# A change to a kernel

A Trainium2 kernel in raw Bass. Each change is traced through the code before it is run; then its result is given, and at the end why.

## The inputs

From the reference program:

~~~python
D_MODEL = 1024
BATCH = 1
SEQ = 512
DEPTH = 2
DEC_BATCH = 8
DEC_SEQ = 16
PAST_LEN = 512
CHUNK = 64
MIX_WIDTH = D_MODEL
RET_HEADS = 4
RET_HEAD_DIM = 64
RET_WIDTH = RET_HEADS * RET_HEAD_DIM
FOX_HEADS = 8
FOX_HEAD_DIM = 64
FOX_WIDTH = FOX_HEADS * FOX_HEAD_DIM
CONV_DIM = MIX_WIDTH - RET_WIDTH - FOX_WIDTH
CONV_W = 3
FFN_CONV_W = 3
D_FF = 256 * ((8 * D_MODEL // 3 + 255) // 256)
FOX_QBLOCK = 128
ROPE_BASE = 10000.0
NORM_EPS = 1e-6
PROJ_SIZES = (RET_WIDTH,) * 4 + (FOX_WIDTH,) * 3 + (FOX_HEADS,) + (CONV_DIM,) * 3
PROJ_DIM = sum(PROJ_SIZES)
kernel_name = "hybrid_streaming_retention_fox_conv"
_drawn_inputs = setup_inputs
def setup_inputs(seed: int = 0) -> dict:
    key = jax.random.key(seed)
    ks = jax.random.split(key, 24)
    f32 = jnp.float32
    nrm = lambda k, shape, sc: jax.random.normal(k, shape, f32) * sc
    return {
        "x_prompt": nrm(ks[0], (BATCH, SEQ, D_MODEL), 1.0),
        "x_sample": nrm(ks[1], (DEC_BATCH, DEC_SEQ, D_MODEL), 1.0),
        "cache_fox_k": nrm(ks[2], (DEPTH, DEC_BATCH, PAST_LEN, FOX_HEADS, FOX_HEAD_DIM), 1.0),
        "cache_fox_v": nrm(ks[3], (DEPTH, DEC_BATCH, PAST_LEN, FOX_HEADS, FOX_HEAD_DIM), 1.0),
        "cache_fox_logf": jax.nn.log_sigmoid(jax.random.uniform(ks[4], (DEPTH, DEC_BATCH, PAST_LEN, FOX_HEADS), f32, 1.0, 6.0)),
        "state_ret": nrm(ks[5], (DEPTH, DEC_BATCH, RET_HEADS, RET_HEAD_DIM, RET_HEAD_DIM), 0.3),
        "state_conv": nrm(ks[6], (DEPTH, DEC_BATCH, CONV_W - 1, CONV_DIM), 1.0),
        "state_ffn_conv": nrm(ks[7], (DEPTH, DEC_BATCH, FFN_CONV_W - 1, D_FF), 1.0),
        "norm_mix": 1.0 + nrm(ks[8], (DEPTH, D_MODEL), 0.02),
        "w_in": nrm(ks[9], (DEPTH, D_MODEL, PROJ_DIM), D_MODEL ** -0.5),
        "ret_gn_gain": 1.0 + nrm(ks[10], (DEPTH, RET_WIDTH), 0.02),
        "fox_q_gain": 1.0 + nrm(ks[11], (DEPTH, FOX_HEADS, FOX_HEAD_DIM), 0.02),
        "fox_k_gain": 1.0 + nrm(ks[12], (DEPTH, FOX_HEADS, FOX_HEAD_DIM), 0.02),
        "fox_f_bias": jax.random.uniform(ks[13], (DEPTH, FOX_HEADS), f32, 1.0, 6.0),
        "conv_w": nrm(ks[14], (DEPTH, CONV_W, CONV_DIM), CONV_W ** -0.5),
        "w_out": nrm(ks[15], (DEPTH, MIX_WIDTH, D_MODEL), MIX_WIDTH ** -0.5),
        "norm_ffn": 1.0 + nrm(ks[16], (DEPTH, D_MODEL), 0.02),
        "w_gate": nrm(ks[17], (DEPTH, D_MODEL, D_FF), D_MODEL ** -0.5),
        "w_up": nrm(ks[18], (DEPTH, D_MODEL, D_FF), D_MODEL ** -0.5),
        "ffn_conv_w": nrm(ks[19], (DEPTH, FFN_CONV_W, D_FF), FFN_CONV_W ** -0.5),
        "w_down": nrm(ks[20], (DEPTH, D_FF, D_MODEL), D_FF ** -0.5),
    }
def setup_inputs(seed=0):
    import zlib
    import numpy as np
    out = dict(_drawn_inputs(seed))
    spreads = {}
    factors = {'ret_gn_gain': 6.532, 'fox_q_gain': 8.0, 'fox_k_gain': 2.873}
    for name, (base, spread) in spreads.items():
        noise = np.random.default_rng([zlib.crc32(name.encode()), seed]).standard_normal(out[name].shape)
        drawn = base * np.exp(spread * noise) if base else spread * noise
        out[name] = __import__('jax').numpy.asarray(drawn.astype(out[name].dtype))
    for name, factor in factors.items():
        out[name] = (out[name] * factor).astype(out[name].dtype)
    return out
~~~

## The kernel

This version passes the check below. Parts that the changes do not touch are left out, as marked.

~~~python
from contextlib import ExitStack
import numpy as np
import concourse.bass as bass
from concourse import mybir
F32 = mybir.dt.float32
F32R = mybir.dt.float32r
BF16 = mybir.dt.bfloat16
ACT = mybir.ActivationFunctionType
ALU = mybir.AluOpType
X = mybir.AxisListType.X
P = 128
D = 1024
KT = D // P
SEQ, NB, NS, PAST = 512, 8, 16, 512
NTOK = SEQ + NB * NS
TT = NTOK // P
TP = SEQ // P
TS = TP
# ... lines 19 to 27 left out
HALF = NTOK // 2
PADDED = 2 + SEQ + NB * (NS + 2)
NY = PADDED - 2
# ... lines 31 to 34 left out
SLOTS = 3
FL, CC, CH, CB, WO, G0 = 4, 22, 24, 26, 28, 36
# ... lines 37 to 40 left out
assert SLABS % SLOTS == 0 and 6 % SLOTS == 0
# ... lines 42 to 48 left out
def tables():
# ... lines 50 to 56 left out
    pos = np.stack([t * P + p for t in range(TP)] + [PAST + p % NS], 1)
# ... lines 58 to 60 left out
    left = np.stack([SEQ - 1 - (t * P + p) for t in range(TP)] + [NS - 1 - p % NS], 1)
# ... lines 62 to 85 left out
class Banks:
# ... lines 87 to 106 left out
        bank, before, per = self.jobs[key]
# ... lines 108 to 111 left out
    def wait_room(self, eng, key, l, it=None):
        eng.wait_ge(self.free[self.bank(key)], self.count(key, l, it))
    def wait_full_before(self, eng, key, l, it=None):
        eng.wait_ge(self.full[self.bank(key)], self.count(key, l, it) - 1)
    def wait_full(self, eng, key, l, it=None):
        eng.wait_ge(self.full[self.bank(key)], self.count(key, l, it))
    def wait_taken(self, eng, key, l, it=None):
        eng.wait_ge(self.free[self.bank(key)], self.count(key, l, it) + 1)
    def wait_all_taken(self, eng, keys, l):
        last = {self.bank(key): key for key in sorted(keys, key=lambda key: self.jobs[key][1])}
        for key in last.values():
            self.wait_taken(eng, key, l)
# ... lines 124 to 127 left out
def ret_units():
    return [(h, jb) for h in range(RH) for jb in range(TP)]
def fox_units():
    return [(h, qb) for h in range(FH) for qb in range(TP)]
# ... lines 132 to 144 left out
def plan_banks(banks):
# ... lines 146 to 173 left out
    j("rso", 2)
# ... lines 175 to 183 left out
    for n, k in enumerate(("cc_", "ch_", "cb_")):
# ... lines 185 to 215 left out
def build(nc, a):
    with ExitStack() as ctx:
# ... lines 218 to 222 left out
        B = Banks([sem(f"full{i}") for i in range(8)], [sem(f"free{i}") for i in range(8)])
# ... lines 224 to 235 left out
        def region(*groups):
            start, ends, out = top[0], [], []
            for g in groups:
                o = start
                for name, shape, dt in g:
                    t, o = at(name, shape, dt, o)
                    out.append(t)
                ends.append(o)
            top[0] = max(ends)
            return out
# ... lines 246 to 249 left out
        maskb = own("maskb", [P, (2 + NB) * P], BF16)
        raw = own("raw", [P, SLOTS, 1024])
        whi = own("whi", [P, SLOTS, 1024], F32R)
        wlo = own("wlo", [P, SLOTS, 1024], F32R)
        x = own("x", [P, TT, D])
        hhi = own("hhi", [P, KT, NTOK], F32R)
        hlo = own("hlo", [P, KT, NTOK], F32R)
# ... lines 257 to 262 left out
        lfx = own("lfx", [P, TP, 40])
# ... lines 264 to 270 left out
        ftap = own("ftap", [P, 2, 3])
        (fqg, fkg, gng, qbd) = region(
            [("fqg", [P, FW], F32), ("fkg", [P, FW], F32), ("gng", [P, RW], F32)],
            [("qbd", [P, 2, 640], F32)])
        (gains, os_, ncc) = region(
            [("gains", [P, D], F32)],
            [("os", [P, 4, P], F32), ("ncc", [P, PAST], F32R)])
        eb = own("eb", [P, 2, P], F32R)
        (fqT, fkT, fv, guhi, gulo, gact) = region(
            [("fqT", [P, 4, NTOK], F32), ("fkT", [P, 4, NTOK], F32), ("fv", [P, TT, FW], F32)],
            [("guhi", [P, 2, NTOK], F32R), ("gulo", [P, 2, NTOK], F32R), ("gact", [P, 2, NY], F32)])
        gs = own("gs", [P, TT, RW])
        (rT, kw, rv, decp, decs, s0, kb, kT, vb, rows, gpad, gu, _, lrows) = region(
            [("rT", [P, 4, NTOK], F32), ("kw", [P, TT, RW], F32), ("rv", [P, TT, RW], F32),
             ("decp", [P, RH, SEQ], F32), ("decs", [P, RH, P], F32), ("s0", [P, 2, NB * HD], F32)],
            [("kb", [P, 4, FW], F32), ("kT", [P, 4, PAST], F32), ("vb", [P, 2, 4, FW], F32)],
            [("rows", [NTAP, CW + DFF], F32)],
            [("gpad", [P, 2, PADDED], F32), ("gu", [P, 2, NTOK], F32), ("gap", [P, 512], F32),
             ("lrows", [NLAST, CW + DFF], F32)])
        (upad, ccs, flr, gnd, gnsq, lc, lcd, lexp, nct) = region(
            [("upad", [P, 2, PADDED], F32), ("ccs", [P, 2, NTOK], F32)],
            [("flr", [FH, NTOK], F32)],
            [("gnd", [P, TT * RH, HD], F32), ("gnsq", [P, TT * RH, HD], F32)],
            [("lc", [P, 4, 64], F32), ("lcd", [P, 4, 2, 64], F32), ("lexp", [P, P], F32),
             ("nct", [P, 512], F32R)])
        (xn, tA, n2, n1, ptr, vm, rso, qw, oc, ycv, pf, pTf, ps, pTs) = region(
            [("xn", [P, 2, D], F32)],
            [("tA", [P, 2, 512], F32), ("n2", [P, 2, 512], F32), ("n1", [P, 512], F32)],
            [("ptr", [P, 3, 512], F32), ("vm", [P, 2, 512], F32), ("rso", [P, 2 * P], F32),
             ("qw", [P, 2, P], F32)],
            [("oc", [P, 2, NTOK], F32), ("ycv", [P, 2, NY], F32)],
            [("pf", [P, 3, 512], F32), ("pTf", [P, 2, 512], F32)],
            [("ps", [P, 2, 640], F32), ("pTs", [P, 2, 640], F32)])
        SS, VAR, RS = 0, 8, 16
        FSS, FVAR, FRS = (32, 176), (80, 224), (128, 272)
        GS, GM, GQ, GV, GR = 320, 340, 360, 380, 400
        NM, RSUM, REC = 420, 452, 484
        SB = 516
        def col(c, n=1, rows_=P):
            return small[0:rows_, c:c + n]
        consts_in = sem("consts_in")
        masks_in = sem("masks_in")
        x_in = [sem(f"x_in{t}") for t in range(TT)]
        y_stored = sem("y_stored")
        pool_const = sem("pool_const")
        sel_ready = sem("sel_ready")
        raw_in = [sem(f"raw_in{i}") for i in range(SLOTS)]
        hi_split = sem("hi_split")
        lo_split = sem("lo_split")
        slab_used = sem("slab_used")
        rows_in = sem("rows_in")
        gains_in = sem("gains_in")
        foxg_in = sem("foxg_in")
        lc_in = sem("lc_in")
        dec_in = sem("dec_in")
        s0_in = sem("s0_in")
        k_in = sem("k_in")
        v_in = [sem(f"v_in{i}") for i in range(2)]
# ... lines 329 to 362 left out
        cat_hi = sem("cat_hi")
        cat_lo = sem("cat_lo")
        nmax = sem("nmax")
# ... lines 366 to 385 left out
        for first, k in ((CC, "cc_"), (CH, "ch_"), (CB, "cb_")):
            mark(first, 2, (k, 1, 1))
        for n in range(2):
            mark(WO + 4 * n, 4, ("wo", n, 4))
# ... lines 390 to 394 left out
        HIS, CATS = 9, 2
        def wait_used(eng, n, l, it=None):
            if it is not None:
                j = n
                if j < 0:
                    assert j == -1
                    eng.wait_ge(B.full[B.bank(("d", "loop", 0, 1))], B.count(("d", "loop", 0, 1), l, it) - 1)
                elif j in (0, 4):
                    eng.wait_ge(slab_used, l * USED + it * 2 + (USED0 + 1 + j // 4))
                else:
                    key = {1: ("g", "loop", 1, 1), 2: ("d", "loop", 0, 4), 3: ("d", "loop", 1, 4)}[j]
                    B.wait_full(eng, key, l, it)
            elif n >= 0:
                if n in used_index:
                    eng.wait_ge(slab_used, l * USED + used_index[n] + 1)
                else:
                    B.wait_full(eng, final[n], l)
        def wait_k_stored(eng, t, l):
            half = t % 2
            eng.wait_ge(k_stored[half], l * (16 * ((TT + 1 - half) // 2)) + 16 * (t // 2 + 1))
        def slot(n):
            return n % SLOTS
        LPS = SLABS // SLOTS
        def wait_loaded(eng, n, l, it=None):
            v = l * (16 * LPS) + 16 * (n // SLOTS + 1)
            eng.wait_ge(raw_in[slot(n)], v if it is None else v + it * 32)
        def nth(n, l, it=None, more=1):
            v = l * SLABS + n + more
            return v if it is None else v + it * 6
        def width(n):
            return 4 * FH if n in (FL, FL + 1) else 1024
        parted = sem("parted")
# ... lines 427 to 442 stand in the diff
                sp.wait_ge(lo_split, nth(n, l, it, 1))
                apart(sp)
                dst = raw[:, slot(n), 0:width(n)].rearrange("p (k n) -> p k n", k=src.shape[1])
                sp.dma_start(dst, src).then_inc(raw_in[slot(n)], 16)
            def slab_src(n, l):
                w = a["w_in"]
                if n in (FL, FL + 1):
                    return w_tile(w, l, 4 * (n - FL), 4, COL_FL, FH)
                if n < CC:
                    c, i = divmod(n if n < FL else n - C0, 4)
                    return w_tile(w, l, 2 * i, 2, 512 * c, 512)
                if n < WO:
                    c, i = divmod(n - CC, 2)
                    return w_tile(w, l, 4 * i, 4, COL_CONV + CW * (1, 2, 0)[c], CW)
                if n < G0:
                    c, i = divmod(n - WO, 4)
                    return w_tile(a["w_out"], l, 2 * i, 2, 512 * c, 512)
                w, i = (a["w_gate"], n - G0) if n < G0 + 2 else (a["w_up"], n - G0 - 2)
                return w_tile(w, l, 4 * i, 4, 0, 256)
            def up_src(w, l, it, i):
                v = w[bass.ds(l, 1)].rearrange("o (k p) n -> p (o k) n", p=P)
                return v[:, 4 * i:4 * i + 4, bass.ds(it * 256 + 256, 256)]
# ... lines 465 to 476 left out
            with sp.Fori(0, DEPTH) as l:
# ... lines 478 to 519 left out
                sp.dma_start(a["p_fox_logf"][bass.ds(l, 1)].rearrange("o b (t p) h -> p (o b t) h", p=P),
                             lf[:, 0:TP, :]).then_inc(stores, 16)
# ... lines 522 to 525 left out
                for t in range(TT):
                    sp.wait_ge(fn_ready, l * (2 * TT) + TT + t + 1)
                    if t < TP:
# ... lines 529 to 531 left out
                    sp.dma_start(dst, n2[:, t % 2, :]).then_inc(k_stored[t % 2], 16)
# ... lines 533 to 535 left out
                sp.dma_start(a["p_fox_v"][bass.ds(l, 1)].rearrange("o b (t p) h d -> p (o b t) (h d)", p=P),
                             fv[:, 0:TP, :]).then_inc(stores, 16)
# ... lines 538 to 554 left out
                sp.wait_ge(cat_lo, l * CATS + CATS)
# ... lines 556 to 558 left out
                with sp.Fori(0, PAIRS - 1) as it:
                    for j in range(6):
                        src = (up_src(a["w_gate"], l, it, j) if j < 2 else down_src(l, it, j - 2) if j < 4
                               else up_src(a["w_up"], l, it, j - 4))
                        load(LOOP0 + j, l, src, it)
# ... lines 564 to 576 left out
            for t in range(TP):
# ... lines 578 to 581 left out
        def _(pool):
            for b in range(8):
                pool.sem_inc(B.free[b], 1)
            pool.sem_inc(lo_split, SLOTS)
# ... lines 586 to 601 left out
            def pads(u, ft, hist, n):
                dst = u[:, ft:ft + n, 2 + SEQ:].rearrange("p f (b s) -> p f b s", b=NB)[:, :, :, 0:2]
                for f in range(n):
                    src = hist[f]
                    yield dst[:, f], src
            with pool.Fori(0, DEPTH) as l:
# ... lines 608 to 611 left out
                for t in range(TT):
                    pool.wait_ge(rot_ready, l * TT + t + 1)
                    B.wait_full(pool, "taps", l) if t == 0 else None
                    pool.tensor_tensor(kw[:, t, :].rearrange("p (h d) -> p h d", h=RH),
                                       n2[:, t % 2, 256:512].rearrange("p (h d) -> p h d", h=RH),
# ... lines 617 to 652 left out
                def queries(b, u):
                    for par in range(2):
                        dst = qbd[64 * par:64 * par + 64, u, :].rearrange("p (c s) -> p c s", c=4)[:, :, 16 * par:16 * par + 16]
                        src = fqT[64 * par:64 * par + 64, :, SEQ:][:, :, bass.ds(b * 16, 16)]
                        pool.tensor_copy(dst, src)
# ... lines 658 to 665 left out
                B.wait_taken(pool, ("fs", FH - 1, TP - 1), l)
# ... lines 667 to 677 left out
                pool.wait_ge(cat_lo, l * CATS + CATS)
# ... lines 679 to 704 left out
        def _(act):
            split_to = [0]
            def split(n, l, it=None):
                wait_loaded(act, n, l, it)
                act.activation(whi[:, slot(n), 0:width(n)], raw[:, slot(n), 0:width(n)], ACT.Copy).then_inc(hi_split, 1)
            def upto(n, l):
                while split_to[0] <= n:
                    wait_used(act, split_to[0] - SLOTS, l)
                    split(split_to[0], l)
                    split_to[0] += 1
            def split_loop(j, l, it):
                wait_used(act, j - SLOTS, l, it)
                split(LOOP0 + j, l, it)
            def norm(which, l, splits):
                for t in range(TT + 1):
                    if t < TT:
                        act.wait_ge(x_in[t], 16)
                        act.wait_ge(x_done, l * (2 * TT) + (which * TT + TT + t + 1))
                        if t >= 2:
                            B.wait_full(act, ("hT", which, t - 2, 1), l)
                        act.activation(xn[:, t % 2, :], x[:, t, :], ACT.Square, accum_out=col(SS + t)).then_inc(sumsq, 1)
                    if t > 0:
                        for g in range(2):
                            B.wait_full(act, ("hT", which, t - 1, g), l)
                            act.activation(hhi[:, 4 * g:4 * g + 4, (t - 1) * P:t * P],
                                           bank[B.bank(("hT", which, t - 1, g))][:, :].rearrange("p (k n) -> p k n", k=4),
# ... lines 731 to 736 stand in the diff
                def evac(key, out, l, it=None, view=None):
                    B.wait_full(act, key, l, it)
                    src = bank[B.bank(key)][:, :] if view is None else view(bank[B.bank(key)])
                    act.activation(out, src, ACT.Copy).then_inc(B.free[B.bank(key)], 1)
                def quad(b):
                    return b[:, :].rearrange("p (c n) -> p c n", c=4)
                norm(0, l, {0: 1, 1: 2})
                upto(FL + 1, l)
                evac("taps", taps[:, :, :], l, view=lambda b: b[:, 0:NCT * NTAP].rearrange("p (c n) -> p c n", c=NCT))
                upto(C0 + 4, l)
                for half in range(2):
                    evac(("fl", half), flr[:, half * HALF:(half + 1) * HALF], l, view=lambda b: b[0:FH, 0:HALF])
                upto(C0 + 6, l)
                def turned(name, dst, n, l):
                    for t in range(TT):
                        evac((name, t), dst[:, :, t * P:(t + 1) * P], l, view=quad)
                        if t in (1, 3, 4) and n is not None:
                            upto(n + (1, 3, 4).index(t), l)
                turned("rt", rT, C0 + 7, l)
                for t in range(TT):
                    B.wait_full(act, ("c", 1, t), l)
                    bk = bank[B.bank(("c", 1, t))]
                    act.activation(gs[:, t, :], bk[:, 256:512], ACT.Silu).then_inc(silu_ready, 1)
                    act.activation(rv[:, t, :], bk[:, 0:256], ACT.Copy).then_inc(B.free[B.bank(("c", 1, t))], 1)
                upto(C0 + 10, l)
                evac("rst", pst[:, :, :], l, view=lambda b: b[:, 0:2 * HD].rearrange("p (c n) -> p c n", c=2))
                evac("rso", rso[:, :], l, view=lambda b: b[:, 0:2 * P])
                upto(C0 + 11, l)
# ... lines 765 to 767 left out
                act.activation(n1[:, 80:120], n1[:, 40:80], ACT.Exp, scale=-1.0).then_inc(fl_e, 1)
                act.wait_ge(fl_z, l * 2 + 2)
                act.activation(n1[:, 160:200], n1[:, 120:160], ACT.Ln).then_inc(fl_e, 1)
                for c in (2, 3):
                    k_ = C0 + 4 * c + 3
                    upto(k_ + 2, l)
                    for t in range(TT):
                        B.wait_full(act, ("c", c, t), l)
                        n_ = (c - 2) * TT + t
                        if n_ >= 2:
                            act.wait_ge(fss, l * (2 * TT) + (n_ - 1))
                        act.activation(tA[:, t % 2, :], bank[B.bank(("c", c, t))][:, :], ACT.Square).then_inc(fsq, 1)
                        if t == 1:
                            upto(k_ + 3, l)
                    turned(*(("qT", fqT) if c == 2 else ("kT", fkT)), k_ + 4, l)
                k_ = C0 + 19
                for t in range(TT):
                    evac(("c", 4, t), fv[:, t, :], l)
                    if t == 1:
                        upto(k_ + 3, l)
                act.wait_ge(oret, l + 1)
                for key, dst, r_, r0 in (("cs", ncp, 8, 32), ("cc", ncc, 64, 64)):
                    B.wait_full(act, key, l)
                    bk = bank[B.bank(key)]
                    act.activation(dst[0:r_, :], bk[0:r_, :], ACT.Copy, scale=-1.0)
                    act.activation(nct[r0:r0 + r_, :], bk[r0:r0 + r_, :], ACT.Copy, scale=-1.0).then_inc(nct_ready, 1)
                act.wait_ge(wcn_ready, l + 1)
                act.activation(ncn[0:64, :], wcn[0:64, :], ACT.Copy)
                act.activation(wcnh[64:128, :], wcn[64:128, :], ACT.Copy).then_inc(nct_ready, 1)
                upto(k_ + 4, l)
                act.wait_ge(nc_ready, l + 1)
# ... lines 799 to 807 stand in the diff
                    if n < NU:
# ... lines 809 to 814 stand in the diff
                    if 2 <= n < NU + 2:
                        h, qb = units[n - 2]
                        N = P * (qb + 1)
                        evac(("ft", h, qb), pTf[:, n % 2, 0:N], l, view=lambda b: b[:, 0:N])
                    if n >= 3:
                        h, qb = units[n - 3]
                        if h % 2 and qb == TP - 1:
                            key = ("fo", h // 2)
                            B.wait_full(act, key, l)
                            act.activation(hhi[:, 2 + h // 2, 0:SEQ], bank[B.bank(key)][:, :], ACT.Copy).then_inc(cat_hi, 1)
                for g in range(3):
                    w_ = 256 if g < 2 else P
                    B.wait_full(act, ("orT", g), l)
                    act.activation(hhi[:, 0:2, 256 * g:256 * g + w_],
                                   bank[B.bank(("orT", g))][:, :].rearrange("p (r c) -> p r c", r=2)[:, :, 0:w_],
                                   ACT.Copy).then_inc(cat_hi, 1)
                def step(tag, ahead, now, nb, it=None):
                    if ahead is not None:
                        for p_ in (0, 2):
                            evac(("kt", tag, p_), kT[:, p_, :], l, it)
                    if now is not None:
                        evac(("pt", tag, 0), pTs[:, now, 0:512], l, it)
                    if ahead is not None:
                        act.wait_ge(smax, nb)
                        o = SB + 8 * ahead
                        for key, c0, n_, acc in ((("ss", tag), 0, 512, 3), (("sn", tag), 512, P, 4)):
                            act.activation(ps[:, ahead, c0:c0 + n_], bank[B.bank(key)][:, 0:n_], ACT.Exp, bias=col(o + 2),
# ... lines 842 to 849 left out
                act.activation(hhi[:, 2:6, SEQ:], os_[:, :, :], ACT.Copy).then_inc(cat_hi, 1)
                upto(G0 + 1, l)
                norm(1, l, {1: G0 + 2})
                def gate(tag, it=None):
                    for i in range(4):
# ... lines 855 to 857 left out
                        for c0, c1, t0 in token_pieces(half):
                            src = bank[B.bank(key)][:, c0:c1]
                            if t0 is None:
                                ins = act.activation(gpad[:, ft, 2 + SEQ:].rearrange("p (b s) -> p b s", b=NB)[:, :, 2:],
                                                     src.rearrange("p (b s) -> p b s", b=NB), ACT.Copy)
                            else:
                                ins = act.activation(gpad[:, ft, 2 + t0:2 + t0 + c1 - c0], src, ACT.Copy)
# ... lines 865 to 870 left out
                upto(G0 + 4, l)
                silu(l * (2 * PAIRS))
                upto(G0 + 5, l)
                with act.Fori(0, PAIRS - 1) as it:
                    split_loop(2, l, it)
                    B.wait_room(act, ("d", "loop", 0, 1), l, it)
                    act.activation(guhi[:, :, :], gu[:, :, :], ACT.Copy).then_inc(gu_hi, 1)
# ... lines 878 to 885 left out
                act.activation(guhi[:, :, :], gu[:, :, :], ACT.Copy).then_inc(gu_hi, 1)
                for g in range(6):
                    B.wait_full(act, ("last", g), l)
                    act.activation(lrows[:, g * 512:(g + 1) * 512], bank[B.bank(("last", g))][0:NLAST, :],
                                   ACT.Copy).then_inc(B.free[B.bank(("last", g))], 1)
                B.wait_full(act, ("d", "end", 1, 4), l)
        @block.vector
        def _(dve):
# ... lines 894 to 899 left out
            def upto(n, l):
                while split_to[0] <= n:
                    split(split_to[0], l)
                    split_to[0] += 1
            def lo(out, full_, hi):
                return dve.tensor_tensor(out, full_, hi.bitcast(F32), ALU.subtract)
            def norm(which, l, splits):
                for t in range(TT + 1):
                    if t < TT:
# ... lines 909 to 911 left out
                        dve.scalar_tensor_tensor(out=xn[:, t % 2, :], in0=x[:, t, :], scalar=col(RS + t), in1=gains[:, :],
                                                 op0=ALU.mult, op1=ALU.mult).then_inc(xn_ready, 1)
                    if t > 0:
                        for g in range(2):
                            key = ("hT", which, t - 1, g)
                            dve.wait_ge(h_hi, l * (4 * TT) + which * (2 * TT) + 2 * (t - 1) + g + 1)
                            lo(hlo[:, 4 * g:4 * g + 4, (t - 1) * P:t * P],
                               bank[B.bank(key)][:, :].rearrange("p (k n) -> p k n", k=4),
                               hhi[:, 4 * g:4 * g + 4, (t - 1) * P:t * P]).then_inc(B.free[B.bank(key)], 1)
                    if t in splits:
                        upto(splits[t], l)
# ... lines 923 to 930 left out
            with dve.Fori(0, DEPTH) as l:
                split_to[0] = 0
                norm(0, l, {0: 1, 1: 2})
                upto(C0 + 5, l)
                cs = K("cs").rearrange("p (t s d) -> p t s d", t=TT, s=2)
                for t in range(TT):
# ... lines 937 to 941 left out
                    ta = tA[:, 0, :]
                    tb = tA[:, 1, :].rearrange("p (h s d) -> p h s d", h=8, s=2)
# ... lines 944 to 955 left out
                    nv = n2[:, t % 2, :].rearrange("p (h s d) -> p h s d", h=8, s=2)
                    dve.tensor_tensor(nv[:, :, 0, :], tav[:, :, 0, :], tb[:, :, 0, :], ALU.subtract)
                    dve.tensor_tensor(nv[:, :, 1, :], tav[:, :, 1, :], tb[:, :, 1, :], ALU.add).then_inc(rot_ready, 1)
                    if t in (0, 3):
                        upto(C0 + 6 + t // 3, l)
                upto(C0 + 10, l)
# ... lines 962 to 967 left out
                for n, (h, jb) in enumerate(ret_units()):
# ... lines 969 to 971 left out
                    dve.tensor_tensor(ptr[:, n % 3, 0:N], bank[B.bank(key)][:, 0:N], decp[:, h, 0:N],
                                      ALU.mult).then_inc(B.free[B.bank(key)], 1)
                dve.tensor_tensor(qw[:, :, :], rT[:, 0:2, SEQ:], K("qdec").rearrange("p (c n) -> p c n", c=2),
                                  ALU.mult).then_inc(qw_ready, 1)
                for par in range(2):
                    key = f"rss{par}"
                    B.wait_full(dve, key, l)
                    dve.tensor_tensor(ptr[:, 1, :].rearrange("p (c r n) -> p c r n", c=2, r=2)[:, :, par, :],
# ... lines 980 to 982 left out
                for h in range(RH):
# ... lines 984 to 987 left out
                    dve.tensor_tensor(vm[:, h % 2, :].rearrange("p (b e) -> p b e", b=NB),
# ... lines 989 to 991 left out
                B.wait_full(dve, "rso", l)
# ... lines 993 to 1012 left out
                upto(C0 + 11, l)
# ... lines 1014 to 1021 left out
                _, az, e, u_, lnu, d_, r_, q_, w_, o_ = (n1[:, 40 * i:40 * i + 40] for i in range(10))
# ... lines 1023 to 1044 left out
                dve.tensor_copy(lfx[:, :, 0:8], lf[:, 0:TP, :])
                dve.tensor_copy(lfx[:, :, 32:40], lf[:, 0:TP, :])
                dve.drain().then_inc(lf_ready, 1)
                for c in (2, 3):
                    i = c - 2
                    k_ = C0 + 4 * c + 3
                    upto(k_ + 2, l)
                    gain = fqg if c == 2 else fkg
                    for t in range(TT + 1):
                        if t < TT:
                            dve.wait_ge(fsq, l * (2 * TT) + i * TT + t + 1)
                            dve.tensor_reduce(col(FSS[i] + 8 * t, 8), heads(tA[:, t % 2, :]), X, ALU.add).then_inc(fss, 1)
                        if t > 0:
# ... lines 1058 to 1061 left out
                            dve.tensor_tensor(heads(n1[:, :]), heads(bank[B.bank(key)][:, :]),
# ... lines 1063 to 1074 left out
                            dve.tensor_tensor(n2[:, s_ % 2, :], n1[:, :], gain[:, :], ALU.mult).then_inc(fn_ready, 1)
                        if t == 2:
                            upto(k_ + 3, l)
# ... lines 1078 to 1081 left out
                    upto(k_ + 4, l)
                upto(C0 + 19 + 3, l)
# ... lines 1084 to 1098 left out
                lo(ncn[64:128, :], wcn[64:128, :], wcnh[64:128, :]).then_inc(nc_ready, 1)
                upto(C0 + 19 + 4, l)
                def by_batch(ap):
                    return ap.rearrange("p (b s) -> p b s", b=NB)
                def mul_bank(out_of, key, other):
                    ft, half = key[-2:]
                    for c0, c1, t0 in token_pieces(half):
                        src = bank[B.bank(key)][:, c0:c1]
                        t1 = None if t0 is None else t0 + c1 - c0
                        ins = dve.tensor_tensor(out_of(ft, t0, t1), by_batch(src) if t0 is None else src, other(ft, t0, t1),
# ... lines 1109 to 1115 left out
                def conv_out(buf):
                    return lambda ft, t0, t1: (by_batch(buf[:, ft, NY - NB * (NS + 2):NY])[:, :, 2:] if t0 is None
                                               else buf[:, ft, t0:t1])
                def conv(out, u, ft, tap):
                    ins = dve.tensor_scalar(out[:, ft, 0:NY], u[:, ft, 0:NY], tap(0), None, ALU.mult)
                    for j in (1, 2):
                        dve.drain()
                        ins = dve.scalar_tensor_tensor(out=out[:, ft, :], in0=u[:, ft, j:j + NY], scalar=tap(j),
                                                       in1=out[:, ft, :], op0=ALU.mult, op1=ALU.add)
                    return ins
                dve.wait_ge(hist_u, l + 1)
                wait_k_stored(dve, TT - 2, l)
                wait_k_stored(dve, TT - 1, l)
                for i in range(4):
                    key = ("ch_", i // 2, i % 2)
                    B.wait_full(dve, key, l)
                    B.wait_taken(dve, ("cc_", i // 2, i % 2), l)
                    mul_bank(in_padded(upad), key, plain(ccs)).then_inc(B.free[B.bank(key)], 1)
                dve.drain().then_inc(u_ready, 1)
                upto(CH + 3, l)
                B.wait_taken(dve, "taps", l)
                for ft in range(2):
                    conv(ycv, upad, ft, lambda j: taps[:, ft, 16 + j:17 + j])
                dve.drain()
                for i in range(4):
# ... lines 1141 to 1155 stand in the diff
                        m = n - 1
                        h, qb = units[m]
                        N = P * (qb + 1)
                        B.wait_taken(dve, ("fs", h, qb), l)
                        dve.reciprocal(col(REC + m), col(RSUM + m))
                        dve.drain()
                        dve.tensor_scalar(pf[:, m % 3, 0:N], pf[:, m % 3, 0:N], col(REC + m), None, ALU.mult).then_inc(pnorm, 1)
                    if n >= 4:
                        h, qb = units[n - 4]
                        if h % 2 and qb == TP - 1:
                            key = ("fo", h // 2)
                            dve.wait_ge(cat_hi, l * HIS + 2 + h // 2)
                            lo(hlo[:, 2 + h // 2, 0:SEQ], bank[B.bank(key)][:, :],
                               hhi[:, 2 + h // 2, 0:SEQ]).then_inc(B.free[B.bank(key)], 1)
                for g in range(3):
                    w_ = 256 if g < 2 else P
                    key = ("orT", g)
                    dve.wait_ge(cat_hi, l * HIS + 6 + g)
                    lo(hlo[:, 0:2, 256 * g:256 * g + w_], bank[B.bank(key)][:, :].rearrange("p (r c) -> p r c", r=2)[:, :, 0:w_],
                       hhi[:, 0:2, 256 * g:256 * g + w_]).then_inc(B.free[B.bank(key)], 1)
                def step(tag, ahead, now, b, it=None):
                    if ahead is not None:
# ... lines 1178 to 1181 left out
                    if now is not None:
                        key = ("pt", tag, 1)
                        B.wait_full(dve, key, l, it)
                        dve.tensor_copy(pTs[:, now, 512:640], bank[B.bank(key)][:, 0:P]).then_inc(B.free[B.bank(key)], 1)
                    if ahead is not None:
# ... lines 1187 to 1198 left out
                        dve.tensor_scalar(ps[:, ahead, :], ps[:, ahead, :], col(o + 6), None, ALU.mult).then_inc(snorm, 1)
                    if now is not None:
                        key = ("so", tag)
                        B.wait_full(dve, key, l, it)
                        for par in range(2):
                            src = bank[B.bank(key)][64 * par:64 * par + 64, 0:P].rearrange("p (c s) -> p c s", c=4)
                            ins = dve.tensor_copy(os_[64 * par:64 * par + 64, :, bass.ds(b * 16, 16)],
                                                  src[:, :, 16 * par:16 * par + 16])
# ... lines 1207 to 1214 left out
                dve.wait_ge(cat_hi, l * HIS + HIS)
                lo(hlo[:, 2:6, SEQ:], os_[:, :, :], hhi[:, 2:6, SEQ:]).then_inc(cat_lo, 1)
# ... lines 1217 to 1220 left out
                for c in range(2):
                    upto(WO + 4 * c + 5, l)
                    for t in range(TT):
# ... lines 1224 to 1226 left out
                        elif t == 1:
                            upto(WO + 6, l)
                norm(1, l, {1: G0 + 2})
                upto(G0 + 3, l)
# ... lines 1231 to 1244 left out
                upto(G0 + 4, l)
                gate_conv("pro", 1)
                upto(G0 + 5, l)
                with dve.Fori(0, PAIRS - 1) as it:
# ... lines 1249 to 1252 left out
                    lo(gulo[:, :, :], gu[:, :, :], guhi[:, :, :]).then_inc(gu_ready, 1)
# ... lines 1254 to 1268 left out
                lo(gulo[:, :, :], gu[:, :, :], guhi[:, :, :]).then_inc(gu_ready, 1)
# ... lines 1270 to 1274 left out
        def _(pe):
            ident = K("ident")
            identb = maskb[:, 0:P]
# ... lines 1278 to 1285 left out
            def ready(n, l, it=None):
                pe.wait_ge(lo_split, nth(n, l, it, SLOTS + 1))
# ... lines 1288 to 1306 left out
            def fm_job(n0, keys, l, it=None, parts=(0, 1)):
                for i in parts:
                    ready(n0 + i, l, it)
                    s_ = slot(n0 + i)
                    for key in keys:
# ... lines 1312 to 1315 left out
                        for k in range(4):
                            ws = slice(256 * k + P * ft, 256 * k + P * ft + P)
                            ts = slice(half * HALF, half * HALF + HALF)
                            ins = mm3(out, whi[:, s_, ws], wlo[:, s_, ws], hhi[:, 4 * i + k, ts], hlo[:, 4 * i + k, ts],
# ... lines 1320 to 1324 left out
            def transposes(key, parts, l, it=None):
# ... lines 1326 to 1328 left out
                for dst, src in parts:
                    ins = pe.transpose(dst, src, ident[0:src.shape[0], 0:src.shape[0]])
                fill(ins, key)
            def norm(which, l, after):
                for t in range(TT):
                    pe.wait_ge(xn_ready, l * (2 * TT) + which * TT + t + 1)
                    for g in range(2):
                        key = ("hT", which, t, g)
                        bk = bank[B.bank(key)]
                        transposes(key, [(bk[:, k * P:k * P + P], xn[:, t % 2, (4 * g + k) * P:(4 * g + k + 1) * P])
                                         for k in range(4)], l)
                    after(t)
            def turn(name, src, t, l):
                key = (name, t)
                bk = bank[B.bank(key)]
                transposes(key, [(bk[:, k * P:k * P + P], src[:, k * P:k * P + P]) for k in range(4)], l)
            def chunk0(i, l, tiles=range(TT)):
                tm_slab(i, i, i == 3, (hhi, hlo), 2, 2 * i, [("c", 0, t) for t in range(TT)], l, tiles=tiles)
            def chunk(c, l, name=None, ready_=None):
                for i in range(4):
                    tm_slab(C0 + 4 * c + i, i, i == 3, (hhi, hlo), 2, 2 * i, [("c", c, t) for t in range(TT)], l)
                    if name:
                        for t in TURNS.get(i, ()):
                            ready_(t)
                            turn(name, n2[:, t % 2, :], t, l)
# ... lines 1354 to 1356 left out
            with pe.Fori(0, DEPTH) as l:
# ... lines 1358 to 1369 left out
                for i in range(2):
                    ready(FL + i, l)
                    s_ = slot(FL + i)
                    for half in range(2):
# ... lines 1374 to 1376 left out
                        for k in range(4):
                            ws = slice(k * FH, k * FH + FH)
                            ts = slice(half * HALF, half * HALF + HALF)
                            ins = mm3(bank[B.bank(key)][0:FH, 0:HALF], whi[:, s_, ws], wlo[:, s_, ws], hhi[:, 4 * i + k, ts],
                                      hlo[:, 4 * i + k, ts], i == 0 and k == 0, i == 1 and k == 3)
# ... lines 1382 to 1393 left out
                def chunk2(i, tiles, l):
                    tm_slab(C0 + 8 + i, i, i == 3, (hhi, hlo), 2, 2 * i, [("c", 2, t) for t in range(TT)], l, tiles=tiles)
# ... lines 1396 to 1398 left out
                for n in range(len(units) + 1):
# ... lines 1400 to 1408 left out
                    if n > 0:
# ... lines 1410 to 1415 left out
                        for ib in range(jb, TP):
                            c0 = (ib % 2) * 256 + h * HD
                            key = ("ro", ib // 2)
                            ins = mm(bank[B.bank(key)][:, c0:c0 + HD], ptr[:, m % 3, (ib - jb) * P:(ib - jb + 1) * P],
# ... lines 1420 to 1424 left out
                for h in range(RH):
                    r0 = 64 * (h % 2)
                    for t in range(TP):
                        ins = mm(bank[B.bank("rst")][r0:r0 + 64, (h // 2) * HD:(h // 2 + 1) * HD], kw[:, t, h * HD:(h + 1) * HD],
                                 rv[:, t, h * HD:(h + 1) * HD], t == 0, t == TP - 1)
# ... lines 1430 to 1440 left out
                for h in range(RH):
# ... lines 1442 to 1446 left out
                    ins = mm(bank[B.bank(key)][r0:r0 + 64, :], kw[:, TS, h * HD:(h + 1) * HD], vm[:, h % 2, :], True, True)
# ... lines 1448 to 1456 left out
                B.wait_room(pe, "rso", l)
                for h in range(RH):
                    r0 = 64 * (h % 2)
                    out = bank[B.bank("rso")]
                    c0 = (h // 2) * P
                    mm(out[r0:r0 + 64, c0:c0 + P], rv[:, TS, h * HD:(h + 1) * HD], ptr[:, 1, h * P:(h + 1) * P], h < 2, False)
                    for b in range(NB):
                        ins = mm(out[r0:r0 + 64, c0 + b * NS:c0 + (b + 1) * NS], s0[r0:r0 + 64, h // 2, b * HD:(b + 1) * HD],
                                 qw[r0:r0 + 64, h // 2, b * NS:(b + 1) * NS], False, b == NB - 1)
                fill(ins, "rso")
                chunk2(0, [3], l)
                B.wait_taken(pe, "rso", l)
                transposes("rsoT", [(bank[B.bank("rsoT")][:, hp * P:(hp + 1) * P], rso[:, hp * P:(hp + 1) * P])
# ... lines 1470 to 1478 left out
                for i in range(TP):
                    ins = mm(bank[B.bank("cs")][0:40, :], lfx[:, i, :], K("tri")[:, 384 - P * i:896 - P * i], i == 0, i == TP - 1)
# ... lines 1481 to 1483 left out
                for i in range(TP):
                    ins = mm(bank[B.bank("cc")][:, :], lcd[:, i, :, :].rearrange("p a b -> p (a b)"),
                             K("tri")[:, 384 - P * i:896 - P * i], i == 0, i == TP - 1)
# ... lines 1487 to 1490 left out
                for first, name in ((CC, "cc_"), (CH, "ch_"), (CB, "cb_")):
                    fm_job(first, [(name, i // 2, i % 2) for i in range(4)], l)
                pe.wait_ge(masks_in, 16)
# ... lines 1494 to 1498 left out
                for n in range(NU + 3):
                    if n < NU:
# ... lines 1501 to 1507 left out
                        fill(mm(out[:, N - P:N], identb, maskb[:, P:2 * P], False, True), key)
                    if 2 <= n < NU + 2:
# ... lines 1510 to 1514 left out
                        transposes(key, [(bk[:, k * P:(k + 1) * P], pf[:, m % 3, k * P:(k + 1) * P]) for k in range(qb + 1)], l)
                    if n >= 3:
# ... lines 1517 to 1523 left out
                        for k in range(qb + 1):
                            ins = mm(bank[B.bank(key)][r0:r0 + 64, qb * P:(qb + 1) * P], fv[:, k, h * HD:(h + 1) * HD],
                                     pTf[:, m % 2, k * P:(k + 1) * P], k == 0, k == qb)
                        if h % 2 and qb == TP - 1:
# ... lines 1528 to 1533 left out
                def step(tag, ahead, now, b, it=None):
# ... lines 1535 to 1541 left out
                    if now is not None:
                        pe.wait_ge(snorm, l * NB + nb + 1)
                        for g, ks in enumerate((range(4), range(4, 5))):
                            key = ("pt", tag, g)
                            bk = bank[B.bank(key)]
                            transposes(key, [(bk[:, (k % 4) * P:(k % 4 + 1) * P], ps[:, now, k * P:(k + 1) * P]) for k in ks], l, it)
                    if ahead is not None:
# ... lines 1549 to 1551 left out
                        for name, keys_, sums, n_ in (("ss", lambda p_: kT[:, p_, :], ncc[:, :], PAST),
# ... lines 1553 to 1559 left out
                            if name == "sn":
                                ins = mm(out, identb, maskb[:, bass.ds(b * P + 2 * P, P)], False, True)
                            fill(ins, key)
                    if now is not None:
                        pe.wait_ge(v_in[now], l * 64 + ((nb // 2 + 1) * 16 if it is None else it * 16 + 16))
                        B.wait_taken(pe, ("pt", tag, 0), l, it)
                        B.wait_taken(pe, ("pt", tag, 1), l, it)
                        key = ("so", tag)
                        B.wait_room(pe, key, l, it)
                        for p_ in range(4):
                            for k in range(5):
                                v = vb[:, now, k, p_ * P:(p_ + 1) * P] if k < 4 else fv[:, TS, p_ * P:(p_ + 1) * P]
                                ins = mm(bank[B.bank(key)][:, p_ * 32:(p_ + 1) * 32], v,
                                         pTs[:, now, k * P + 32 * p_:k * P + 32 * p_ + 32], k == 0, k == 4)
                        fill(ins, key)
                step("pro", 0, None, 0)
                with pe.Fori(0, STEPS) as it:
                    step("b0", 1, 0, it * 2 + 1, it)
                    step("b1", 0, 1, it * 2 + 2, it)
                step("p6", 1, 0, NB - 1)
                def out_slab(n, l, tiles=range(TT)):
                    c, i = divmod(n, 4)
# ... lines 1582 to 1590 stand in the diff
                for n in range(SLOTS, 8):
                    out_slab(n, l)
                def gate_part(i, half):
                    fm_job(G0, [("g", "pro", ft, half) for ft in range(2)], l, parts=(i,))
                def first_half(t):
                    if t == TP - 1:
                        for t_ in range(TP - 1):
                            wait_h(1, l, t_)
                    if t >= TP - 1:
                        gate_part(t - (TP - 1), 0)
                norm(1, l, first_half)
                for t in (TP - 1, TS):
                    wait_h(1, l, t)
                for i in range(2):
                    gate_part(i, 1)
                fm_job(G0 + 2, [("u", "pro", i // 2, i % 2) for i in range(4)], l)
                def down(first, tag, it=None):
                    for c in range(2):
                        tm_slab(first + c, 0, True, (guhi, gulo), 2, 0, [("d", tag, c, t) for t in range(TT)], l, it)
                with pe.Fori(0, PAIRS - 1) as it:
                    fm_job(LOOP0, [("g", "loop", i // 2, i % 2) for i in range(4)], l, it)
                    pe.wait_ge(gu_ready, l * PAIRS + it + 1)
# ... lines 1613 to 1620 left out
INS = ("x_prompt", "x_sample", "cache_fox_k", "cache_fox_v", "cache_fox_logf", "state_ret", "state_conv",
# ... lines 1622 to 1628 left out
def kernel(**inputs):
# ... lines 1630 to 1633 left out
    c_tables, c_decay, c_masks = tables()
    arrays = {name: np.ascontiguousarray(inputs[name]) for name in INS}
    arrays.update(c_tables=c_tables, c_decay=c_decay, c_masks=c_masks.astype(ml_dtypes.bfloat16))
    types = {"c_masks": BF16}
# ... lines 1638 to 1644 left out
~~~

## The check

Each version is built for the chip and then run in the instruction-level simulator with its race detector on. The run must end, and the outputs must be finite and agree with the reference within bounds. A version can fail by a data race, a semaphore race, a deadlock, NaN or inf, wrong values, a read of memory that it has not written, or a refusal by the build. The simulator fills memory that was never written with NaN and refuses most reads of bytes that still belong to an earlier tile.

## Change 1, to the kernel above

~~~diff
--- before.py
+++ after.py
@@ -427,16 +427,14 @@
         def apart(eng):
             eng.sem_inc(parted, 1)
         block = ctx.enter_context(nc.Block())
+        def load_x(eng, t):
+            src = a["x_prompt"][0, t * P:(t + 1) * P, :] if t < TP else a["x_sample"].rearrange("b s d -> (b s) d")
+            eng.dma_start(x[:, t, :], src).then_inc(x_in[t], 16)
         @block.sync
         def _(sp):
-            def load_x(t):
-                src = a["x_prompt"][0, t * P:(t + 1) * P, :] if t < TP else a["x_sample"].rearrange("b s d -> (b s) d")
-                sp.dma_start(x[:, t, :], src).then_inc(x_in[t], 16)
-            load_x(0)
+            load_x(sp, 0)
             sp.dma_start(const[:, :], a["c_tables"]).then_inc(consts_in, 16)
-            for t in range(1, TT):
-                load_x(t)
-            sp.dma_start(maskb[:, :], a["c_masks"]).then_inc(masks_in, 16)
+            load_x(sp, 1)
             def w_tile(w, l, k, nk, c, n):
                 return w[bass.ds(l, 1)].rearrange("o (k p) n -> p (o k) n", p=P)[:, k:k + nk, c:c + n]
             def load(n, l, src, it=None):
@@ -731,6 +729,10 @@
                                            ACT.Copy).then_inc(h_hi, 1)
                     if t in splits:
                         upto(splits[t], l)
+            act.wait_ge(x_in[0], 16)
+            for t in range(2, TT):
+                load_x(act, t)
+            act.dma_start(maskb[:, :], a["c_masks"]).then_inc(masks_in, 16)
             act.wait_ge(pool_const, 1)
             with act.Fori(0, DEPTH) as l:
                 split_to[0] = 0
@@ -799,9 +801,7 @@
                 for i in range(4):
                     ft, half = i // 2, i % 2
                     evac(("cc_", ft, half), ccs[:, ft, half * HALF:(half + 1) * HALF], l, view=lambda b: b[:, 0:HALF])
-                upto(WO + 2, l)
-                B.wait_taken(act, ("cb_", 1, 1), l)
-                act.activation(hhi[:, 6:8, :], oc[:, :, :], ACT.Copy).then_inc(cat_hi, 1)
+                upto(WO - 1, l)
                 units = fox_units()
                 NU = len(units)
                 for n in range(NU + 3):
@@ -809,6 +809,11 @@
                         h, qb = units[n]
                         N = P * (qb + 1)
                         key = ("fs", h, qb)
+                        if n == 3:
+                            B.wait_taken(act, ("cb_", 1, 1), l)
+                            act.activation(hhi[:, 6:8, :], oc[:, :, :], ACT.Copy).then_inc(cat_hi, 1)
+                        if n in (6, 10, 14):
+                            upto(WO + (n - 6) // 4, l)
                         act.wait_ge(nmax, l * NU + n + 1)
                         act.activation(pf[:, n % 3, 0:N], bank[B.bank(key)][:, 0:N], ACT.Exp, bias=col(NM + n),
                                        accum_out=col(RSUM + n)).then_inc(B.free[B.bank(key)], 1)
@@ -1141,15 +1146,17 @@
                     key = ("cb_", i // 2, i % 2)
                     B.wait_full(dve, key, l)
                     mul_bank(plain(oc), key, conv_out(ycv)).then_inc(B.free[B.bank(key)], 1)
-                upto(WO + 2, l)
-                dve.wait_ge(cat_hi, l * HIS + 1)
-                lo(hlo[:, 6:8, :], oc[:, :, :], hhi[:, 6:8, :]).then_inc(cat_lo, 1)
                 units = fox_units()
                 NU = len(units)
                 for n in range(NU + 4):
                     if n < NU:
                         h, qb = units[n]
                         B.wait_full(dve, ("fs", h, qb), l)
+                        if n == 4:
+                            dve.wait_ge(cat_hi, l * HIS + 1)
+                            lo(hlo[:, 6:8, :], oc[:, :, :], hhi[:, 6:8, :]).then_inc(cat_lo, 1)
+                        if n in (8, 12, 16):
+                            upto(WO + n // 4 - 2, l)
                         dve.tensor_reduce(col(NM + n), bank[B.bank(("fs", h, qb))][:, 0:P * (qb + 1)], X, ALU.max,
                                           negate=True).then_inc(nmax, 1)
                     if 1 <= n < NU + 1:
@@ -1582,9 +1589,10 @@
                     tm_slab(WO + n, i, i == 3, (hhi, hlo), 2, 2 * i, [("wo", c, t) for t in range(TT)], l, tiles=tiles)
                 pe.wait_ge(cat_lo, l * CATS + 1)
                 B.wait_all_taken(pe, [("fo", p_) for p_ in range(4)] + [("orT", g) for g in range(3)], l)
-                for n in range(SLOTS):
+                for n in range(SLOTS - 1):
                     out_slab(n, l, range(TP))
                 step("p7", None, 1, NB - 1)
+                out_slab(SLOTS - 1, l, range(TP))
                 pe.wait_ge(cat_lo, l * CATS + CATS)
                 for n in range(SLOTS):
                     out_slab(n, l, [TS])
~~~

### Trace

1. Hunks in order.
- SP hunk: `load_x` takes an engine. SP now loads only x tiles 0 and 1, plus `const`.
- ACT prologue: waits `x_in[0]`, then issues x tiles 2..4 and `maskb` (`x_in[2..4]`, `masks_in`).
- ACT before the fox loop: `upto(WO + 2, l)` becomes `upto(WO - 1, l)`. The copy of `oc` into `hhi[:, 6:8, :]` (with its `wait_taken` on cb_ and its `cat_hi` increment) leaves.
- ACT fox loop: that copy lands at n == 3, and splits of WO, WO+1, WO+2 at n = 6, 10, 14.
- DVE: the `lo` of `oc` moves from before the loop to n == 4, and splits of WO..WO+2 to n = 8, 12, 16.
- PE: `out_slab(SLOTS - 1, l, range(TP))` moves behind `step("p7", ...)`.

2. Prologue loads. Tiles 0 and 1 go on SP, tiles 2, 3, 4 on ACT, so each of the five tiles is loaded once and each `x_in[t]` still receives 16 from one DMA. `maskb` has one writer and `masks_in` reaches 16, which PE waits for with `pe.wait_ge(masks_in, 16)`. The Trainium skill's DMA page allows plain loads from the ACT queue (HWDGE). ACT's wait on `x_in[0]` needs only SP's first DMA, which has no printed wait in front of it. In `norm`, `act.wait_ge(x_in[t], 16)` guards each tile. This hunk closes.

3. Split order on ACT and DVE. WO is 28 and SLOTS is 3. On ACT, `upto(27)` runs before the loop, then 28 at n = 6, 29 at n = 10, 30 at n = 14. On DVE the argument `WO + n // 4 - 2` gives 28 at n = 8, 29 at n = 12, 30 at n = 16. ACT's waits for use are on slabs 25, 26, 27, which are conv slabs that PE consumes in `fm_job` before its fox loop. Can this block a cycle? DVE at n = 8 needs ACT's split 28 of n = 6. ACT at n = 6 needs `nmax` of at most 6 for its preceding trips, which DVE gave at n = 5. No printed line makes DVE's first seven trips depend on slab 28. DVE n = 12 and n = 16 are two trips behind ACT n = 10 and n = 14 in the same way. The cycle suspicion closes.

4. PE hunk. Slabs 28 and 29 run before p7 and slab 30 after it; all three then run again with `[TS]`. Step p7 needs ACT, DVE and earlier PE work, and slab 30 was split inside the fox loop. The order of slabs on PE is unchanged, so the use counters seen by later splits on ACT keep their sequence. The body of `tm_slab` is left out, but nothing printed makes p7 depend on slab 30.

5. The moved `oc` copy: who owns those bytes? `region` starts every group at the same place: `start ... = top[0]` and `for g in groups: o = start`. The last region call lists `[("oc", [P, 2, NTOK], F32), ("ycv", ...)]` and `[("pf", [P, 3, 512], F32), ("pTf", ...)]` as separate groups. So `oc` and `pf` both begin at offset 0 of the region. Per partition, with NTOK = 640:
- `oc` ft 0 is bytes 0..2560, ft 1 is 2560..5120.
- `pf` part 0 is 0..2048, part 1 is 2048..4096, part 2 is 4096..6144.

6. First trips on ACT. `units` begins (0,0), (0,1), (0,2), (0,3), so N = 128, 256, 384, 512.
- n = 0 waits `nmax` ≥ l·NU + 1, then writes `pf[:, 0, 0:128]`, bytes 0..512, which is `oc` ft 0 tokens 0..127.
- n = 1 writes bytes 2048..3072: `oc` ft 0 tokens 512..639 and ft 1 tokens 0..127.
- n = 2 writes bytes 4096..5632: `oc` ft 1 tokens 384..639, then into `ycv`.
- n = 3 first does `act.activation(hhi[:, 6:8, :], oc[:, :, :], ACT.Copy)`.
Does any line save `oc` beforehand? No: the copy that did it, formerly before the loop, is the one moved. The values read at n = 3 are softmax numerators in those columns. Previously, DVE's `lo` preceded its first `nmax` increment, so ACT could not reach `pf` until both readers of `oc` had finished.

7. Are the accesses at n = 3 ordered against DVE? DVE normalises `pf[:, m % 3, 0:N]` in place at n = m + 1, after its `nmax` increment of that trip. The m = 1 write (bytes 2048..3072) comes after `nmax` = 3, and the m = 2 write (bytes 4096..5632) after `nmax` = 4. At its copy ACT has waited only for `nmax` ≥ 3 (n = 2) and for cb_ (1,1) taken, which is earlier. ACT's n = 2 exponential lets DVE pass `wait_taken(("fs", 0, 2))` for m = 2, and that precedes the copy. So DVE's writes for m = 1 and m = 2 may fall during ACT's read of bytes 0..5120, with no wait between them.

8. The other reader. DVE at n = 4 waits `cat_hi` ≥ l·HIS + 1, incremented by ACT's copy, then `lo` reads all of `oc`. Right after the copy ACT, still at n = 3, waits `nmax` ≥ 4, which DVE gave at n = 3, and writes `pf[:, 0, 0:512]`, bytes 0..2048. DVE's `lo` holds back only `nmax` = 5. Read and write of bytes 0..2048 are thus also unordered, in every layer. The first overwrite at n = 0 is itself ordered behind DVE's `oc` writes, through `nmax` on the same engine queue, so it is no race but a loss of data.

9. Weighing. Loads, splits and the PE reorder close. The overlay of `oc` by `pf` does not. Two consequences follow: corrupted conv-output columns on every schedule, and unordered read/write pairs between ACT and DVE on the same SBUF bytes. The race detector meets the unordered pair at trips 3 and 4 of the first layer, before outputs are compared. The forecast is a data race.

Verdict before the run: it fails with a data race (chance of passing: 3 in 100).

### Result

The version failed with a data race.

~~~text
RaceCondition: Single-core race (core 0)
READ(oc_118) without proper synchronization with prior op WRITE(pf_120) which is Activation instruction #108, but this READ is only synchronized with Activation instructions through #106.
Prior Instruction I-1805 : ACT Activation wait:S[nmax]>=R[Activation_tmp_1802] out=[dt.float32@pf_120_set+1024:[[1536, 128], [1, 384]], dt.float32@small_64_set+454:[[544, 128], [1, 1]]] in=[dt.float32@bank6_set:[[512, 128], [1, 384]], dt.float32@small_64_set+422:[[544, 128], [1, 1]], 1, 0] func=ActivationFunctionType.Exp  update:S[free6]++1
Current Instruction I-1813 : ACT Activation wait:S[free3]>=R[Activation_tmp_1810] out=[dt.float32r@hhi_55_set+3840:[[5120, 128], [1, 1280]]] in=[dt.float32@oc_118_set:[[1280, 128], [1, 1280]], 0, 1, 0] func=ActivationFunctionType.Copy  update:S[cat_hi]++1
~~~

## Trying a fix

Steps 5 and 6 found the overlay. The message's pair is ACT's own: `I-1805` writes `pf` part 2 at n = 2 (element 1024, 384 wide), and `I-1813` reads `oc` at n = 3. Both readers must finish before the first `nmax`; separating the regions needs unprinted SBUF totals.

~~~diff
--- before.py
+++ after.py
@@ -803,4 +803,6 @@
                     evac(("cc_", ft, half), ccs[:, ft, half * HALF:(half + 1) * HALF], l, view=lambda b: b[:, 0:HALF])
                 upto(WO - 1, l)
+                B.wait_taken(act, ("cb_", 1, 1), l)
+                act.activation(hhi[:, 6:8, :], oc[:, :, :], ACT.Copy).then_inc(cat_hi, 1)
                 units = fox_units()
                 NU = len(units)
@@ -810,7 +812,4 @@
                         N = P * (qb + 1)
                         key = ("fs", h, qb)
-                        if n == 3:
-                            B.wait_taken(act, ("cb_", 1, 1), l)
-                            act.activation(hhi[:, 6:8, :], oc[:, :, :], ACT.Copy).then_inc(cat_hi, 1)
                         if n in (6, 10, 14):
                             upto(WO + (n - 6) // 4, l)
@@ -1147,4 +1146,6 @@
                     B.wait_full(dve, key, l)
                     mul_bank(plain(oc), key, conv_out(ycv)).then_inc(B.free[B.bank(key)], 1)
+                dve.wait_ge(cat_hi, l * HIS + 1)
+                lo(hlo[:, 6:8, :], oc[:, :, :], hhi[:, 6:8, :]).then_inc(cat_lo, 1)
                 units = fox_units()
                 NU = len(units)
@@ -1153,7 +1154,4 @@
                         h, qb = units[n]
                         B.wait_full(dve, ("fs", h, qb), l)
-                        if n == 4:
-                            dve.wait_ge(cat_hi, l * HIS + 1)
-                            lo(hlo[:, 6:8, :], oc[:, :, :], hhi[:, 6:8, :]).then_inc(cat_lo, 1)
                         if n in (8, 12, 16):
                             upto(WO + n // 4 - 2, l)
~~~

ACT's copy now precedes DVE's `lo`, and `lo` precedes every `nmax` increment, so no `pf` write can reach `oc` early. The counts of `cat_hi` and `cat_lo` stay. The load split, the delayed WO splits and the PE reorder remain. The main risk is a fault hidden behind the first one: a left-out load, use count or bank job that relied on slab 30 being split and consumed earlier. No printed line shows one, so passing is likely. Chance of passing: 87 in 100.

The patched version passed the check.

The pass confirms that with both readers of `oc` ahead of the loop the other hunks hold together; none was tested alone, and nothing was run on a chip. The patch cures the fault and gives up moving the copy and `lo` into the loop. "Both readers must finish before the first `nmax`" is too strict: before ACT's first `pf` write suffices. Bytes for `oc` that neither `pf` nor `pTf` covers would also mend it, since ACT writes `pTf` from n = 2 on.

## Why change 1 failed

The rule behind the message: a read of bytes that an earlier instruction wrote, under whatever name, must be ordered after that write's completion, by a semaphore wait or by a drain as in this kernel's `conv`, even when one engine does both. Here ACT writes `pf` part 2 at n = 2 and reads the same bytes as `oc` at n = 3, and nothing between them waits for the write. Before the change, ACT's copy raised `cat_hi`, DVE's `lo` waited for it, and `lo` came before the first `nmax` increment, which ACT's first exponential awaits.

A chip would be harmed: by the code, the n = 0 write replaces conv values in bytes 0..512 before any reader. A wait or a drain before the copy would order the reported pair but would not bring those values back. Not run.

The trace in hindsight. The forecast before the run was right. Steps 5 and 6 decided it: the shared start, and the n = 2 bytes. Step 7 is false in "ACT has waited only for `nmax` ≥ 3 (n = 2) and for cb_ (1,1) taken": at n = 2 ACT also ran `evac(("ft", h, qb), ...)`, which waits for that bank to be full. Its conclusion on m = 1 and m = 2 stands. Step 6 is false in "The values read at n = 3 are softmax numerators" for bytes 0..512: DVE normalises m = 0 before its `nmax` increment of trip 2, which ACT's n = 2 exponential waits for, so those bytes hold normalised weights; they are no conv values either way. Step 9 names the pair as "between ACT and DVE"; the reported pair is ACT's own write and read, which no step tested. The ACT-DVE pairs of steps 7 and 8, not reported, are absent from the patched version. Step 4 rested on the left-out `tm_slab`; the pass of the patched version settles it for the simulator.

To carry over. When a read is moved later past writes to another name, compare the byte ranges of both names in the overlay. Where they overlap and the old values are still needed, every reader must finish before the first overwrite; a wait placed after the overwrite does not help. Check the ordering even where writer and reader are the same engine.
